# A change to a kernel

A Trainium2 kernel in Tile. Each change is traced through the code before it is run; then its result is given, and at the end why.

## The inputs

From the reference program:

~~~python
D_MODEL = 1024
BATCH = 1
SEQ = 1024
DEPTH = 2
CHUNK = 64
Q_BLOCK = 128
N_MIXERS = 2
N_HEADS = 16
HEAD_DIM = 64
D_ATT = N_HEADS * HEAD_DIM
SSM_GROUP = 16
D_SSM = D_MODEL
N_GROUPS = D_SSM // SSM_GROUP
STATE = 64
_FF_RAW = -(-8 * D_MODEL // 3)
D_FF = -(-_FF_RAW // 256) * 256
N_FOX = (DEPTH + 1) // 2
N_S5 = DEPTH // 2
EPS = 1e-6
DT_MIN = 1e-3
DT_MAX = 1e-1
kernel_name = 'hybrid_fox_s5_sandwich_trunk'
~~~

The reference program's inputs, by name, type and shape:

~~~text
x: float32 [1, 1024, 1024]
fox_w_in: float32 [1, 1024, 4112]
fox_b_f: float32 [1, 16]
fox_q_gain: float32 [1, 64]
fox_k_gain: float32 [1, 64]
fox_w_out: float32 [1, 1024, 1024]
s5_w_in: float32 [1, 1024, 1024]
s5_log_dt: float32 [1, 64]
s5_lam_re: float32 [1, 64, 64]
s5_lam_im: float32 [1, 64, 64]
s5_b_re: float32 [1, 64, 64, 16]
s5_b_im: float32 [1, 64, 64, 16]
s5_c_re: float32 [1, 64, 16, 64]
s5_c_im: float32 [1, 64, 16, 64]
s5_d: float32 [1, 1024]
s5_w_glu: float32 [1, 1024, 1024]
s5_w_out: float32 [1, 1024, 1024]
mix_pre_gain: float32 [2, 1024]
mix_post_gain: float32 [2, 1024]
ffn_pre_gain: float32 [2, 1024]
ffn_post_gain: float32 [2, 1024]
ffn_w_gate: float32 [2, 1024, 2816]
ffn_w_up: float32 [2, 1024, 2816]
ffn_w_down: float32 [2, 2816, 1024]
~~~

## The kernel

This version passes the check below. Parts that the changes do not touch are left out, as marked.

~~~python
import math
from contextlib import ExitStack, nullcontext
import concourse.bass as bass
import concourse.tile as tile
from concourse import mybir
from concourse.masks import make_identity
from concourse._compat import with_exitstack
F32 = mybir.dt.float32
F32R = mybir.dt.float32r
AF = mybir.ActivationFunctionType
ALU = mybir.AluOpType
P = 128
D = 1024
NT = 8
NH = 16
HD = 64
FF = 2816
NF = FF // P
EPS = 1e-6
FAR = 1e30
NPG = 38
LNEXP = 'natural_log_exp_and_others'
MAGIC = 1.5 * 2.0 ** 23
PROJ = (0, 1)
AHEAD = 30
GP = 0
AX = 1.0
PTB = (2,)
PVB = (3,)
def f32(ap):
    return ap.bitcast(F32)
class Rings:
    def __init__(self, tc, pool, n):
        self.pool, self.n, self.uid, self.r = pool, n, 0, {}
    def set(self, **rings):
        for k, v in rings.items():
            self.r[k] = [list(v), 0]
    def widen(self, ring, pg):
        l, k = self.r[ring][0], self.r[ring][1] % len(self.r[ring][0])
        self.set(**{ring: l[k:k + 1] + [pg] + l[k + 1:] + l[:k]})
    def __call__(self, ring, shape=(P, D), dt=F32):
        r = self.r[ring]
        pg = r[0][r[1] % len(r[0])]
        r[1] += 1
        self.uid += 1
        return self.pool.tile(list(shape), dt, tag=f"p{pg}", name=f"{ring}_{self.uid}")
class Half:
    def __init__(self, parts, hf):
        self.t, self.c = parts, slice(hf * 512, hf * 512 + 512)
    def __getitem__(self, i):
        return self.t[i[1] // 4][:, i[1] % 4, self.c]
class Operands:
    def __init__(self, T):
        self.T, self.F = T, {}
        self.tiles = {n: T.hp.tile([P, 2, 4, 512], F32R, tag="H", name=T.nm(n)) for n in ("B11", "B21", "B22", "T1")}
    def hold(self, n, i):
        if (n, i) not in self.F:
            self.F[n, i] = self.T.R("hold", (P, 4, 256))
        return self.F[n, i]
    def split(self, n, c, src):
        nc, t = self.T.nc, self.tiles[n]
        nc.scalar.copy(t[:, 0, :, c], src)
        nc.vector.tensor_sub(t[:, 1, :, c], src, f32(t[:, 0, :, c]))
    def put(self, xn, tb, banks):
        T, nc = self.T, self.T.nc
        V = nc.vector
# ... lines 67 to 83 left out
    def late(self, n):
        V, F = self.T.nc.vector, self.F
# ... lines 86 to 98 left out
    def __call__(self, n, k):
        t = self.tiles[n]
        if isinstance(t, list):
            return t[0][k // 2][:, k % 2], t[1][k // 2][:, k % 2]
        return t[:, 0, k], t[:, 1, k]
def weave(*streams):
    st = [[g, 0.0, max(t, 1e-6)] for g, t in streams]
    while st:
        s = min(st, key=lambda e: e[1] / e[2])
        try:
            s[1] += next(s[0])
        except StopIteration:
            st.remove(s)
def run(g):
    for _ in g:
        pass
def chain(*gs):
    for g in gs:
        yield from g
class Trunk:
    def __init__(self, ctx, tc, A, out):
        self.tc, self.nc, self.A, self.out = tc, tc.nc, A, out
        nc = self.nc
        mk = lambda name, bufs, **k: ctx.enter_context(tc.tile_pool(name=name, bufs=bufs, **k))
        self.cst = mk("cst", 1)
        self.hp = mk("hp", 4)
        self.pp = mk("pp", 1)
        self.sm = mk("sm", 4)
        self.sq = mk("sq", 1)
        self.ps = mk("ps", 1, space=bass.MemoryType.PSUM).tile([P, 8 * 512], F32, name="ps")
        self.nS, self.slots = 0, (0, 2)
# ... lines 130 to 132 left out
        self.R.set(raw=[0, 1, 2], wh=[3, 4], wl=[5, 6])
        self.B = {}
        c = self.cst
        self.ident = c.tile([P, P], F32, name="ident")
        make_identity(nc, self.ident)
        nc.scalar.preload_act_table_set("sqrt_and_others")
        self.eps = c.tile([P, 1], F32, name="eps")
        nc.vector.memset(self.eps, EPS)
        self.one = c.tile([P, 1], F32, name="one")
# ... lines 142 to 145 left out
    def nm(self, s):
        self.uid += 1
        return f"{s}{self.uid}"
    def S(self, name, shape=(P, D)):
        self.nS += 1
        return self.bank(self.slots[self.nS % len(self.slots)], 2, shape)
    def bank(self, i, n, shape):
        m = 1
        for x in shape[1:]:
            m *= x
        ps = self.ps[:, i * 512:i * 512 + m]
        if len(shape) == 3:
            ps = ps.rearrange("p (a b) -> p a b", b=shape[2])
        elif len(shape) == 4:
            ps = ps.rearrange("p (a b c) -> p a b c", b=shape[2], c=shape[3])
        return ps
    def pb(self, ring, shape=(P, 512)):
        r = self.B.setdefault(ring, [0])
        bank = ring[r[0] % len(ring)]
        r[0] += 1
        return self.bank(4 + bank, 1, shape)
    def small(self, name, shape=(P, 1)):
        return self.sm.tile(list(shape), F32, tag=name, name=self.nm(name))
    def dram(self, name, shape):
        return self.dr.tile(list(shape), F32, tag=name, name=name)
    def bcast(self, v, n, parts=P):
        return bass.AP(tensor=v.tensor, offset=v.offset, ap=[[0, parts], [1, n]])
    def plan(self, *items):
        self.W += items
    def _load(self, i):
        if i < len(self.W) and i == len(self.loaded) and self.W[i][3] in self.done:
            src, shape = self.W[i][:2]
            raw = self.R(self.W[i][5] if len(self.W[i]) > 5 else "raw", shape)
            self.sp = self.nc.sync.dma_start(raw, src)
            self.loaded.append(raw)
# ... lines 181 to 197 left out
    def split(self, h, l, src):
        with self.tc.high_priority(-100):
            self.hop = self.hcopy(h, src)
            self.lop = self.lsub.tensor_sub(l, src, f32(h))
    def take(self, ahead=1):
        i = self.taken
        self.taken += 1
        for j in range(i, i + 1 + ahead):
            self._cut(j)
        return self.cut[i]
    def cols(self, W, col):
        return (W[:, col:col + P].rearrange("(k p) n -> p k n", p=P), (P, 8, P), ("wh", "wl"), None, None)
    def rows(self, W, row, rings):
        return (W[row:row + P, :], (P, D), rings, None, None)
    def mm3(self, ps, lh, ll, rh, rl, start, stop):
        mm = self.nc.tensor.matmul
        mm(ps, lh, rh, start=start, stop=False)
        mm(ps, lh, rl, start=False, stop=False)
        mm(ps, ll, rh, start=False, stop=stop)
    def fm(self, ps, w, hT, half, step=4):
        wh, wl = w
        h, l = hT[half]
        for k in range(8):
            self.mm3(ps, wh[:, k, :], wl[:, k, :], h[:, k, :], l[:, k, :], k == 0, k == 7)
            if k % step == step - 1:
                yield 0.65 * step
    def new_hT(self):
        return [tuple(self.hp.tile([P, 8, 512], F32R, tag="H", name=self.nm("hT")) for _ in range(2))
                for _ in range(2)]
    def rstd(self, src, junk, part=None, out=None):
        nc = self.nc
        V = nc.vector
# ... lines 230 to 237 left out
        V.tensor_scalar(t, v, rr, rr, op0=ALU.mult, op1=ALU.mult)
        V.tensor_scalar(rr, t, 1.5, rr, op0=ALU.add, op1=ALU.mult)
        return rr
    def halfsum(self, junk, src, names=None):
        s = slice(0, 512)
        t = [self.small(f"sp{i}") if names is None else self.sq.tile([P, 1], F32, tag=f"{names}{i}", name=self.nm("sq"))
             for i in range(3)]
        self.nc.scalar.activation(junk[:, s], src[:, s], AF.Square, accum_out=t[0])
        for o, a, b in ((t[1], 1.0 / D, EPS), (t[2], -0.5 / D, -0.5 * EPS)):
            self.nc.vector.tensor_scalar(o, t[0], a, b, op0=ALU.mult, op1=ALU.add)
        return t[1:]
    def norm(self, src, gain, out, pool=False, junk=None):
        nc = self.nc
        if junk is not None:
            nc.gpsimd.tensor_mul(out, src, gain)
        rr = self.rstd(src, out if junk is None else junk)
        if pool:
            if junk is None:
                nc.gpsimd.tensor_mul(out, src, gain)
            self.poolop = nc.gpsimd.tensor_scalar(out, out, rr, 1.0, op0=ALU.mult, op1=ALU.mult)
        else:
            nc.vector.scalar_tensor_tensor(out, src, rr, gain, op0=ALU.mult, op1=ALU.mult)
    def to_fm(self, xn, hl, banks):
        nc = self.nc
        for k0 in (0, 4):
            ps = self.pb(banks, (P, 4, P))
            for k in range(4):
                nc.tensor.transpose(ps[:, k, :], xn[:, (k0 + k) * P:(k0 + k + 1) * P], self.ident)
            h, l = hl(k0)
            nc.scalar.copy(h, ps)
            nc.vector.tensor_sub(l, ps, f32(h))
    def hT_dst(self, hT, tb):
        h, l = hT[tb // 4]
        c = (tb % 4) * P
        return lambda k0: (h[:, k0:k0 + 4, c:c + P], l[:, k0:k0 + 4, c:c + P])
    def gain(self, ring, v):
        g = self.R(ring)
        self.nc.sync.dma_start(g, self.bcast(v, D))
        return g
    def fox_setup(self):
        nc, A, c = self.nc, self.A, self.cst
        self.bones = c.tile([P, P], F32R, name="bones")
# ... lines 280 to 282 left out
        self.cmask = c.tile([P, P], F32, name="cmask")
# ... lines 284 to 287 left out
        for nm_, s in (("fox_q_gain", -HD ** -0.5), ("fox_k_gain", 1.0)):
            t = c.tile([P, 1], F32, name=nm_ + "c")
# ... lines 290 to 295 left out
        self.bf = c.tile([NH, 1], F32, name="bf")
# ... lines 297 to 299 left out
        raw = self.R("wr", (P, 8, NH))
# ... lines 301 to 324 left out
    def forget_sum(self):
        nc = self.nc
        z, t1, ones = self.fgt
        nc.scalar.activation(t1, z, AF.Abs)
        nc.scalar.activation(t1, t1, AF.Exp, scale=-1.0)
        nc.scalar.activation(t1, t1, AF.Ln, bias=self.one[0:NH])
        nc.vector.scalar_tensor_tensor(t1, z, 0.0, t1, op0=ALU.min, op1=ALU.subtract)
        nc.vector.tensor_tensor_scan(z, ones, t1, 0.0, op0=ALU.mult, op1=ALU.add)
        nc.sync.dma_start(self.csum, z)
    def quarter(self, ps, w, hT, c):
        wh, wl = w
        h, l = hT[0]
        s = slice(256 * c, 256 * c + 256)
        for n, (a, b) in enumerate(((wh, h), (wl, h), (wh, l))):
            for k in range(8):
                self.nc.tensor.matmul(ps[:, s], a[:, k, :], b[:, k, s], start=n == k == 0, stop=n == 2 and k == 7)
            yield 0.9
    def qk_first(self, ws, hT, sts, begin):
        for st in sts:
            st["p"] = [self.R(f"p{i}", dt=F32R) for i in st["pages"]]
        ps = [self.pb(self.proj) for _ in ws]
        for p, w in zip(ps, ws):
            run(self.quarter(p, w, hT, 0))
            next(begin)
        for p, w, st in zip(ps, ws, sts):
            yield from self.quarter(p, w, hT, 1)
            self.qk_out(p, 0, st)
    def qk_proj(self, w, hT, hf, st):
        if "p" not in st:
            st["p"] = [self.R(f"p{i}", dt=F32R) for i in st["pages"]]
        ps = self.pb(self.proj)
        yield from self.fm(ps, w, hT, hf)
        self.qk_out(ps, hf, st)
    def qk_out(self, ps, hf, st):
        nc = self.nc
        X, Y = st[hf] = self.R("pt", (P, 2, 512)), self.R("pt", (P, 2, 512), F32R)
        with self.tc.high_priority(AHEAD):
            nc.scalar.copy(X[:, 1], ps)
            nc.vector.tensor_mul(X[:, 0], X[:, 1], X[:, 1])
        nc.scalar.copy(Y[:, 0], X[:, 0])
        nc.vector.tensor_sub(Y[:, 1], X[:, 0], f32(Y[:, 0]))
    def qk_norm(self, which, hf, st):
        nc = self.nc
        X, Y = st[hf]
# ... lines 369 to 395 left out
        def tr(hf):
            p2 = self.pb(self.proj, (P, 4, 2, HD))
            for i in range(4):
                tb = hf * 4 + i
                nc.tensor.transpose(p2[:, i].rearrange("p a b -> p (a b)"), vf[:, tb * P:tb * P + P], self.ident)
            nc.scalar.copy(vt[hf][:, :, :, 0:HD], p2)
            nc.vector.tensor_sub(vt[hf][:, :, :, HD:P], p2, f32(vt[hf][:, :, :, 0:HD]))
# ... lines 403 to 466 left out
    def attend(self, c, o):
# ... lines 468 to 470 left out
        def load_bias(h):
            An[h] = self.R("An")
            nc.sync.dma_start(An[h], self.bcast(self.csum[h:h + 1, :], D))
        def scores(h, qb):
# ... lines 475 to 481 left out
            for c0 in range(0, nk, 512):
                c1 = min(c0 + 512, nk)
                nc.tensor.matmul(ps[:, c0:c1], qh[:, qs], k[:, c0:c1], start=True, stop=False)
                nc.tensor.matmul(ps[:, c0:c1], ql[:, qs], k[:, c0:c1], start=False, stop=True)
            with self.tc.high_priority(AHEAD):
                m = self.small("mx")
                nc.vector.tensor_tensor_reduce(out=ps[:, :nk], in0=ps[:, :nk], in1=An[h][:, :nk], op0=ALU.add, op1=ALU.min,
                                               scale=1.0, scalar=3e38, accum_out=m)
            p = Pt[h, qb] = self.R("Pt")
# ... lines 491 to 497 left out
        def sums(hp, heads):
            n = 8 * heads
            p2, r, x = self.pb(PTB, (P, P))[0:n], self.small("ri", (16, P))[0:n], self.R("RI")
            nc.tensor.transpose(p2, rs[hp].rearrange("p a b -> p (a b)")[:, 0:n], self.ident)
            nc.vector.reciprocal(r, p2)
            nc.sync.dma_start(self.ri_d[hp][0:n], r)
            for i in range(heads):
                nc.sync.dma_start(x[i * 64:i * 64 + 64], self.bcast(self.ri_d[hp][i * 8:i * 8 + 8], D, 64))
            ri[hp] = x
        def transposes(h, qb):
# ... lines 508 to 512 left out
            for g in range(0, qb + 1, 4):
                n = min(4, qb + 1 - g)
                if g:
                    yield 0.11 * 4
# ... lines 517 to 523 left out
        def values(h, j):
            h2, vt = h % 2, c[h // 2]["v"]
            if h2 == 0 and j == 3:
                o[h // 2] = self.R("o")
            r = slice(h2 * 64, h2 * 64 + 64)
# ... lines 529 to 538 left out
            if j % 2 == 0:
                d = o[h // 2][r, (j // 2) * 512:(j // 2) * 512 + 512]
                nc.scalar.copy(d, pv[h][64 - h2 * 64:128 - h2 * 64])
                nc.vector.tensor_add(d, d, pv[h][r])
                if j == 0 and h < NH - 1 and (h2 or h == NH - 2):
                    s = slice(0, P if h2 else HD)
                    nc.gpsimd.tensor_mul(o[h // 2][s], o[h // 2][s], ri.pop(h // 2)[s])
        load_bias(0)
        for i in range(len(units) + 3):
            hp = min(i, len(units) - 1) // 16
            if i < len(units):
                h, qb = units[i]
                if qb == 7:
                    yield 0.0, hp
                scores(h, qb)
                if qb == 2 and h + 1 < NH:
                    load_bias(h + 1)
                yield 0.16 * (qb + 1), hp
            if 1 <= i <= len(units):
# ... lines 558 to 560 left out
                yield 0.11 * (qb % 4 + 1), hp
                if qb == 0 and h < NH - 1 and (h % 2 or h == NH - 2):
                    sums(h // 2, 1 + h % 2)
            if i >= 3 and (i - 3) % 2 == 1:
                h, qb = units[i - 3]
                values(h, qb // 2)
                yield 0.22 * (qb + 1), hp
    def fox(self, hT, og_d, begin, outr):
        c = [{} for _ in range(8)]
        o = [None] * 8
        weave((self.qkv(hT, c[0], 0, begin), 9.0), (begin, 4.0))
        self.proj = PROJ
        self.R.set(pt=list(range(25, 29)))
        att = self.attend(c, o)
        held = [next(att)]
        def until(hp):
            while held and held[0][1] <= hp:
                yield held[0][0]
                held.clear()
                for x in att:
                    held.append(x)
                    break
        for hp in range(8):
            if hp == 7:
                a, f, b = self.qkp
                pages = f + [15, 16, 29, 33] + a + b + [17, 18, 19]
                self.R.set(woh=pages[0::2], wol=pages[1::2], **outr)
            fill = [self.pre_out(4)] if hp == 7 else [self.qkv(hT, c[hp + 1], hp + 1)]
            if hp:
                fill.insert(GP, self.gate(hp - 1, o, hT, og_d))
            weave((until(hp), 28.5 * AX), (chain(*fill), 34.0 * (hp < 7) + 10.4 * (hp > 0)))
        run(self.gate(7, o, hT, og_d))
    def pre_out(self, n):
        self.wo_pre = []
        for _ in range(n):
            self.wo_pre.append(self.take())
            yield 2.0
    def out_proj(self, xload, gpost, gpre, x_d, order, ops, start):
        nc, R = self.nc, self.R
        ws = self.wo_pre
        act = self.take()
        while len(ws) < 8:
            ws.append(self.take())
        g1, g2 = self.gain("gn", gpost), self.gain("gn", gpre)
        lo, hi = slice(0, 512), slice(512, D)
        def after(tb, ps):
            x, y = R("x"), R("y")
            nc.sync.dma_start(x, xload(tb))
            self.norm(ps, g1, y)
            nc.vector.tensor_add(x, x, y)
            nc.sync.dma_start(x_d[:, tb, :], x)
            y = R("y")
            self.norm(x, g2, y)
            return y
        def after_halves(tb, ps):
            stt = nc.vector.scalar_tensor_tensor
            x, y = R("x"), R("y")
            nc.sync.dma_start(x, xload(tb))
            sp = self.halfsum(y, ps)
            yield
            rr = self.rstd(ps, y, sp)
            z = R("y")
            for c in (lo, hi):
                stt(y[:, c], ps[:, c], rr, g1[:, c], op0=ALU.mult, op1=ALU.mult)
                nc.vector.tensor_add(x[:, c], x[:, c], y[:, c])
                if c is lo:
                    sp = self.halfsum(z, x)
            nc.sync.dma_start(x_d[:, tb, :], x)
            rr = self.rstd(x, z, sp)
            for c in (lo, hi):
                stt(z[:, c], x[:, c], rr, g2[:, c], op0=ALU.mult, op1=ALU.mult)
            yield z
        pend = []
        for tb in order:
            sh, sl = act if tb == order[0] else self.take()
            ps = self.S("pso")
            last = tb == order[-1]
            seq = [(k, c) for k in range(8) for c in (lo, hi)]
            if last:
                seq, a = [(k, c) for c in (lo, hi) for k in range(8)], after_halves(tb, ps)
            for i, (k, c) in enumerate(seq):
                self.mm3(ps[:, c], sh[:, k, :], sl[:, k, :], ws[k][0][:, c], ws[k][1][:, c], k == 0, k == 7)
                if i == (12 if last else 9) and pend:
                    ops.put(*pend.pop(0), (0, 1, 2, 3))
                if last and i == 7:
                    next(a)
            if not last:
                pend.append((after(tb, ps), tb))
        start()
        y = next(a)
        self.X0 = 2 - self.slots[self.nS % 2]
        return lambda: ops.put(y, tb, (2, 3))
    def ffn_plan(self, i, g_d, extra=()):
        A = self.A
# ... lines 655 to 664 left out
        V, sh, lo, hi, op = self.nc.vector, (P, 2, 512), slice(0, 512), slice(512, 1024), ("wdh", "wdl")
        def rows(r):
            return (Wd[r * P:r * P + P, :], (P, D), None, None, None)
        def sums(first, second):
            def cut(raw):
                b = self.cut[-1]
                t, h, l = self.R("t"), self.R("wdh", sh, F32R), self.R("wdl", sh, F32R)
                if second:
                    V.tensor_sub(t[:, hi], b[:, hi], b[:, lo])
                    V.tensor_sub(t[:, lo], raw[:, hi], t[:, hi])
                    V.tensor_sub(t[:, hi], raw[:, lo], t[:, lo])
                else:
                    V.tensor_sub(t[:, lo], raw, b[:, hi])
                    V.tensor_sub(t[:, hi], b[:, hi], b[:, lo])
                self.split(h, l, t.rearrange("p (a c) -> p a c", a=2))
                return h, l
            return cut
        def ga(x, k0=None):
            src = g_d[x][k0].rearrange("p (a c) -> p a c", a=2) if x < 3 else g_d[3][k0:min(k0 + 2, n)].rearrange("k p c -> p k c")
            m = src.shape[1]
            self.plan((src, (P, m, 512), ("gh", "gl"), None, None, "gr"))
# ... lines 686 to 694 left out
        for p in range(0, n, 2):
            ga(3, p)
            src = W2[p:min(p + 2, n), :, 1, hi].rearrange("k q c -> q k c")
            self.plan((src, (P, src.shape[1], 512), op, None, None))
    def gate_up(self, B, g_d, beside=iter(()), when=lambda p, s: False):
        nc, R = self.nc, self.R
        V = nc.vector
        n = NF // 2
        raws, S, E, Z, U = {}, {}, {}, {}, {}
        def load(p, m):
            if p < n:
                raws[p, m] = [self.take(0) for _ in range(2)]
        def split(ring, names, key, src):
            if ring == "a2":
                t = R("a2", (P, 2, 4, P), F32R)
                h, l = t[:, 0], t[:, 1]
            else:
                h, l = R(ring + "h", (P, 8, P), F32R), R(ring + "l", (P, 8, P), F32R)
            nc.scalar.copy(h, src)
            V.tensor_sub(l, src, f32(h))
            for i, x in enumerate(names):
                s = slice(4 * i, 4 * i + 4)
                E[key + (x,)] = h[:, s], l[:, s]
        def e1(p, m):
            if p != 1:
                split("a", ("A11", "A12"), (p, m), raws[p, m][0])
        def sa(p, m):
            r1, r2 = raws[p, m]
            t = S[p, m] = R("S", (P, 8, P))
            V.tensor_add(t[:, 0:4], r2[:, 0:4], r2[:, 4:8])
            V.tensor_sub(t[:, 4:8], t[:, 0:4], r1[:, 0:4])
            split("a", ("S1", "S2"), (p, m), t)
        def sb(p, m):
            t, r2 = raws[p, m]
            V.tensor_sub(t[:, 0:4], t[:, 0:4], r2[:, 0:4])
            V.tensor_sub(t[:, 4:8], t[:, 4:8], S.pop((p, m))[:, 4:8])
            split("a", ("S3", "S4"), (p, m), t)
        def e4(p, m):
            split("a2", ("A22",), (p, m), raws.pop((p, m))[1][:, 4:8])
        def mm(p, m, a, b, bank, start):
            h, l = E.pop((p, m, a))
            for k in range(4):
                bh, bl = B(b, k)
                for i, (x, y) in enumerate(((h, bh), (h, bl), (l, bh))):
                    nc.tensor.matmul(bank, x[:, k], y, start=start and k == i == 0, stop=True, skip_group_check=True)
        lo, hi = slice(0, 512), slice(512, 1024)
        prep = {2: lambda p: sa(p, 1), 3: lambda p: sb(p, 0), 4: lambda p: (e4(p, 0), load(p + 1, 0)),
# ... lines 742 to 758 left out
        for p, s in order:
# ... lines 760 to 764 left out
            if s == 0:
                zs[p] = [[R(r)] for r in ("s", "ez" if p == 1 and "ez" in R.r else "up")]
                if p == 1:
                    R.r.pop("ez", None)
# ... lines 769 to 772 left out
            def silu(m, x, src=None):
                if not m:
                    nc.scalar.activation(x, x if src is None else src, AF.Silu)
            def times(i, c, by=None):
                s, u = z[0][i][:, c], z[1][i][:, c]
                V.tensor_mul(s, s, u if by is None else by)
# ... lines 779 to 781 left out
            X, Y, Q = (bank[i, m] for i in "XYZ")
# ... lines 783 to 807 left out
                times(0, hi)
                g0, g1, q0, q1 = *z[0], *z[1]
                V.tensor_add(q0[:, hi], g0[:, hi], g1[:, hi])
                V.tensor_sub(q0[:, lo], g0[:, lo], g0[:, hi])
                nc.sync.dma_start(g_d[0][p][:, lo], g0[:, lo])
                nc.sync.dma_start(g_d[1][p][:, hi], g1[:, hi])
                nc.sync.dma_start(g_d[2][p], q0)
            elif s == 13:
                V.tensor_sub(q1[:, lo], q0[:, hi], g0[:, lo])
                V.tensor_sub(q1[:, hi], g1[:, lo], q1[:, lo])
                nc.sync.dma_start(g_d[0][p][:, hi], g1[:, lo])
                nc.sync.dma_start(g_d[1][p][:, lo], q1[:, lo])
                nc.sync.dma_start(g_d[3][p], q1[:, hi])
            if (p, s) == (n - 1, 9):
                for i in range(self.taken, self.taken + 4):
                    self._load(i)
            if (p, s) == (1, 1):
                end()
            if (p, s) in ((1, 2), (1, 3), (0, 4)):
                B.late(f"T{s}")
            if p == 1 and s < 4:
                continue
            if s in prep and (p + 1 < n or s < 7):
                prep[s](p)
            elif s == 7:
                e4(p, 1)
            if p == 0 and s > 11:
                prep[s - 10](1)
            if when(p, s):
                next(beside, None)
        yield
    def down(self, finish, begin=lambda tb, m: None, beside=iter(()), steps=((),) * 3, extra=0, last=3,
             within=lambda tb: None, behind=None):
        nc, R = self.nc, self.R
        V = nc.vector
        n = NF // 2
        lo, hi = slice(0, 512), slice(512, 1024)
        m = {tb: R("m") for tb in (4, 5, 6, 7, 0, 1, 2, 3)}
        X, Y = ([self.bank(2 * tb + i, 1, (P, 512)) for tb in range(4)] for i in (0, 1))
        def mm(bank, g, w, j, tb, start):
            t = slice(tb * P, tb * P + P)
            for i, (x, y) in enumerate(((g[0], w[0]), (g[0], w[1]), (g[1], w[0]))):
                nc.tensor.matmul(bank, x[:, j, t], y[:, j], start=start and i == 0, stop=True, skip_group_check=True)
        out = ()
        for ph in range(3):
            for p in range(n):
                g = self.take()
                if ph:
                    self.take()
                w = self.take()
                for tb in range(4):
                    mm(X[tb], g, w, 0, tb, p == ph == 0)
                    mm(Y[tb], g, w, 1, tb, p == 0)
                if ph == 0 and p < extra:
                    self.take()
                if (ph, p) == (2, n // 2):
                    for tb in range(4):
                        begin(tb, m[tb])
                if p in steps[ph]:
                    with ExitStack() as st:
                        for i in out:
                            st.enter_context(self.tc.issue_after(i.ins))
                        next(beside, None)
            with self.tc.high_priority(AHEAD):
                for tb in range(4):
# ... lines 873 to 885 left out
        for i, grp in enumerate([[j] for j in js[:-last]] + [js[-last:]]):
            t, a = self.taken, 2 if behind else 1
            ops = [(self.take(a), self.take(a)) for j in grp]
            if behind and len(grp) > 1:
                behind(m, t)
            for tb in range(4):
                for j, (g, w) in zip(grp, ops):
                    for k in range(min(2, n - 2 * j)):
                        mm(Y[tb], g, w, k, tb, False)
                if len(grp) > 1:
# ... lines 896 to 899 left out
    def exp(self, x, out, tmp):
        V = self.nc.vector
        n, r, q = tmp(), tmp(), tmp()
        V.tensor_scalar(r, x, -87.3, 88.7, op0=ALU.max, op1=ALU.min)
        V.tensor_scalar(n, r, 1.0 / math.log(2.0), MAGIC, op0=ALU.mult, op1=ALU.add)
        V.tensor_scalar_sub(n, n, MAGIC)
        V.tensor_scalar(n, n, -126.0, 127.0, op0=ALU.max, op1=ALU.min)
        hi = 0.693359375
        V.scalar_tensor_tensor(r, n, -hi, r, op0=ALU.mult, op1=ALU.add)
        V.scalar_tensor_tensor(r, n, hi - math.log(2.0), r, op0=ALU.mult, op1=ALU.add)
        V.tensor_scalar_mul(q, r, 1.0 / 5040)
        for k in (720, 120, 24, 6, 2, 1):
# ... lines 912 to 915 left out
        V.scalar_tensor_tensor(q, q, 1.0, e, op0=ALU.add, op1=ALU.mult)
        V.scalar_tensor_tensor(out, x, -87.3, q, op0=ALU.is_ge, op1=ALU.mult)
    def s5_small(self):
        nc, A, c, R = self.nc, self.A, self.cst, self.R
        V = nc.vector
        tt, ts, stt = V.tensor_tensor, V.tensor_scalar, V.scalar_tensor_tensor
        rw = R("s5t0", (32, 8, P))
        cnt = [4]
        def tmp2():
            cnt[0] += 1
            return rw[:, cnt[0] - 1, 0:2]
# ... lines 927 to 931 left out
        self.exp(dt, dt, tmp2)
        dtb = dt[:, :, None].to_broadcast([32, 2, HD])
        for i in range(2):
            V.tensor_mul(rw[:, 2 + i].rearrange("a (b p) -> a b p", b=2), rw[:, i].rearrange("a (b p) -> a b p", b=2), dtb)
# ... lines 936 to 941 left out
        def tmp():
            used[0] += 1
            return w[:, used[0] - 1]
        L = [tmp() for _ in range(4)]
# ... lines 946 to 953 left out
        m8 = self.m8 = c.tile([P, 32], F32, name="m8")
        tt(m8, mag, mag, op=ALU.mult)
        tt(m8, m8, m8, op=ALU.mult)
        tt(m8, m8, m8, op=ALU.mult)
        yield
        hpi = c.tile([P, 1], F32, name="hpi")
        V.memset(hpi, math.pi / 2)
        ang, n, r = (w[:, 8 + 3 * i:11 + 3 * i] for i in range(3))
        sn, cs = w[:, 17], w[:, 18]
        used[0] = 19
        for i, k in enumerate((1.0, 8.0, 128.0)):
            V.tensor_scalar_mul(ang[:, i], th, k)
        C1 = 6.28125
        C2 = math.floor((2 * math.pi - C1) * 2 ** 20) / 2 ** 20
        C3 = 2 * math.pi - C1 - C2
        LIM = 3.141592
        ts(n, ang, 1.0 / (2 * math.pi), MAGIC, op0=ALU.mult, op1=ALU.add)
        V.tensor_scalar_sub(n, n, MAGIC)
        for k, (x, o) in zip((C1, C2, C3), ((ang, r), (r, r), (r, r))):
            stt(o, n, -k, x, op0=ALU.mult, op1=ALU.add)
        ts(r, r, LIM, -LIM, op0=ALU.min, op1=ALU.max)
        nc.scalar.activation(sn, r[:, 0], AF.Sin)
        nc.scalar.activation(cs, r[:, 0], AF.Abs)
        nc.scalar.activation(cs, cs, AF.Sin, bias=hpi, scale=-1.0)
        pw = R("pw", (P, 2, 9, 32))
        self.braw = R("s5w0", (P, 2, 32, 16))
        for i, k in enumerate(("s5_b_re", "s5_b_im")):
            nc.sync.dma_start(self.braw[:, i], A[k][0].rearrange("(a b) p c -> (b p) a c", b=2))
        Pre, Pim = pw[:, 0], pw[:, 1]
        self.ph, R2 = R("R1", (P, 2, 32, 16)), R("R2", (P, 1024))
        self.bs = R2[:, 512:640].rearrange("p (q g m) -> p q g m", q=4, g=2)
        self.rr5, self.g5 = R2[:, 896:904], R2[:, 904:912]
        self.dd = R2[0:16, 640:768].rearrange("p (a b) -> p a b", b=16)
        v = A["mix_pre_gain"][1]
        nc.sync.dma_start(self.g5, bass.AP(tensor=v.tensor, offset=v.offset, ap=[[1, P], [P, 8]]))
        V.memset(Pre[:, 0], 1.0)
        V.memset(Pim[:, 0], 0.0)
        tt(Pre[:, 1], mag, cs, op=ALU.mult)
        tt(Pim[:, 1], mag, sn, op=ALU.mult)
        X = self.ph.rearrange("p i a n -> p n (i a)")
        V.memset(X[:, 0], 0.0)
        V.tensor_copy(X[:, 1], r[:, 1:3].rearrange("p i a -> p (i a)"))
        self.mpi = c.tile([P, 2], F32, name="mpi")
        V.memset(self.mpi[:, 0:1], -math.pi)
        V.memset(self.mpi[:, 1:2], -math.pi / 2)
        kk = R("s5t2", (P, 2, 16, 32))
        def powers(X, top):
            n = 1
            while n < top:
                c_ = min(n, top - n)
                self.cmul(X[:, 0, n + 1:n + 1 + c_], X[:, 1, n + 1:n + 1 + c_], X[:, 0, 1:1 + c_], X[:, 1, 1:1 + c_],
                          X[:, 0, n:n + 1].to_broadcast([P, c_, 32]), X[:, 1, n:n + 1].to_broadcast([P, c_, 32]),
                          kk[:, 0, :c_], kk[:, 1, :c_])
                n += c_
        yield
        powers(pw, 8)
        yield
        n, N = 1, kk.rearrange("p i n a -> p (i n a)").rearrange("p (n m) -> p n m", m=64)
        while n < 15:
            c_ = min(n, 15 - n)
            x, q = X[:, n + 1:n + 1 + c_], N[:, :c_]
            tt(x, X[:, 1:1 + c_], X[:, n:n + 1].to_broadcast([P, c_, 64]), op=ALU.add)
            ts(q, x, 1.0 / (2 * math.pi), MAGIC, op0=ALU.mult, op1=ALU.add)
            V.tensor_scalar_sub(q, q, MAGIC)
            stt(x, q, -C1, x, op0=ALU.mult, op1=ALU.add)
            stt(x, q, C1 - 2 * math.pi, x, op0=ALU.mult, op1=ALU.add)
            ts(x, x, LIM, -LIM, op0=ALU.min, op1=ALU.max)
            n += c_
            if n == 8:
                yield
        z = self.z = c.tile([P, 2, 32], F32, name="z5")
        u1, u2, u3, nre = tmp(), tmp(), tmp(), tmp()
        ar, ai = Pre[:, 1], Pim[:, 1]
        tt(u1, lre, lre, op=ALU.mult)
        tt(u2, lim, lim, op=ALU.mult)
        tt(u1, u1, u2, op=ALU.add)
        V.reciprocal(u1, u1)
        V.tensor_scalar_add(nre, ar, -1.0)
        for o, (a1, b1, a2, b2), op in ((0, (nre, lre, ai, lim), ALU.add), (1, (ai, lre, nre, lim), ALU.subtract)):
            tt(u2, a1, b1, op=ALU.mult)
            tt(u3, a2, b2, op=ALU.mult)
            tt(u2, u2, u3, op=op)
            tt(z[:, o], u2, u1, op=ALU.mult)
        self.pw = pw
    def cmul(self, ore, oim, xr, xi, yr, yi, k1, k2):
        tt = self.nc.vector.tensor_tensor
        tt(k1, xr, yr, op=ALU.mult)
        tt(k2, xi, yi, op=ALU.mult)
        tt(ore, k1, k2, op=ALU.subtract)
        tt(k1, xr, yi, op=ALU.mult)
        tt(k2, xi, yr, op=ALU.mult)
        tt(oim, k1, k2, op=ALU.add)
    def s5_params(self):
        nc, A, R = self.nc, self.A, self.R
        yield from self.s5_small()
        yield
        braw, kk = self.braw, R("s5w1", (P, 2, 32, 16))
        nc.vector.tensor_scalar_mul(braw[:, 1], braw[:, 1], -1.0)
        self.bb = R("bb", (P, 2, 32, 16))
        zr, zi = (self.z[:, i, :, None].to_broadcast([P, 32, 16]) for i in range(2))
        self.cmul(self.bb[:, 0], self.bb[:, 1], braw[:, 0], braw[:, 1], zr, zi, kk[:, 0], kk[:, 1])
        craw = [R(f"s5w{i}", (P, 8, 2, HD)) for i in range(2)]
        for i, k in enumerate(("s5_c_re", "s5_c_im")):
            for d in range(2):
                nc.sync.dma_start(craw[i][:, :, d], A[k][0].rearrange("(t g) c p -> (g c) t p", g=8))
        self.cc = R("cc", (P, 2, 32, 16))
        for i in range(2):
            yield
            ps = self.S("psC", (P, 8, P))
            for t in range(8):
                nc.tensor.transpose(ps[:, t], craw[i][:, t].rearrange("p d s -> p (d s)"), self.ident)
            for d in range(2):
                r = slice(d * 64, d * 64 + 64)
                nc.scalar.copy(self.cc[r, i].rearrange("p (t a) c -> p t a c", t=8),
                               ps[r].rearrange("p t (a b c) -> p t a b c", b=2, c=16)[:, :, :, d])
        yield
        self.T_d, self.rot_d, self.cp_d = (self.dram(n, [8, P, D]) for n in ("T_d", "rot_d", "cp_d"))
        self.KT_d = self.dram("KT_d", [8, 16, D])
        sh, G = (P, 4, 8, 16), nc.gpsimd
        half = [slice(i * 64, i * 64 + 64) for i in range(2)]
        def finish(ch, bp):
            ps = self.S("psT", (P, 4, 2, P))
            for q in range(4):
                for i in range(2):
                    nc.tensor.transpose(ps[:, q, i], bp[:, i, q].rearrange("p j c -> p (j c)"), self.ident)
            T = R("s5w1", (P, D))
            nc.scalar.copy(T, ps.rearrange("p a b c -> p (a b c)"))
            nc.sync.dma_start(self.T_d[ch], T)
        bp = None
        for ch in range(8):
# ... lines 1084 to 1096 left out
            nc.sync.dma_start(dd.rearrange("p a b -> p (a b)"),
                              bass.AP(tensor=v.tensor, offset=v.offset + ch * P, ap=[[0, 16], [1, P]]))
            G.tensor_mul(dd, dd, self.ident[0:16, None, 0:16].to_broadcast([16, 8, 16]))
            yield
            with self.tc.issue_after(self.sp.ins):
# ... lines 1102 to 1106 left out
            KT = R("s5w1", (16, 4, 2, P))
            for gi in range(2):
                nc.scalar.copy(KT[:, :, gi], pk[gi * 64:gi * 64 + 16])
            KT = KT.rearrange("p q g n -> p (q g) n")
# ... lines 1111 to 1119 left out
    def s5_rot(self):
        act, sh = self.nc.scalar.activation, (P, 4, 8, 16)
        mpi, hpi = self.mpi[:, 0:1], self.mpi[:, 1:2]
        for ch in range(8):
            pr = slice(4 * ch, 4 * ch + 4)
            x, y = self.R("rx", sh), self.R("ry", (P, 2) + sh[1:])
            with self.tc.high_priority(-150):
                self.nc.vector.tensor_tensor(x, self.ph[:, 0, pr, None, :].to_broadcast(sh),
                                             self.ph[:, 1, pr, 0:8, None].to_broadcast(sh), op=ALU.add)
                act(y[:, 0], x, AF.Abs)
                act(y[:, 1], x, AF.Abs, bias=hpi)
# ... lines 1131 to 1137 left out
    def pwr(self, i, o, pr):
        return self.pw[:, i, o:o + 8, pr].rearrange("p n a -> p a n")[:, :, :, None].to_broadcast((P, 4, 8, 16))
    def coef(self, X, i, pr):
        return X[:, i, pr, None, :].to_broadcast((P, 4, 8, 16))
    def prod(self, eng, out, x1, y1, x2, y2, op, k):
        eng.tensor_tensor(out, x1, y1, op=ALU.mult)
        eng.tensor_tensor(k, x2, y2, op=ALU.mult)
        eng.tensor_tensor(out, out, k, op=op)
    def s5_tables(self, ch):
# ... lines 1147 to 1158 left out
        M, KT = self.M[ch % 3], self.KT_d[ch].rearrange("p (g n) -> p g n", n=P)
# ... lines 1160 to 1162 left out
    def s5_states(self, ch):
        nc, R = self.nc, self.R
        V = nc.vector
# ... lines 1166 to 1174 left out
        E = [self.pb((0, 1), (P, 4, P)) for _ in range(2)]
# ... lines 1176 to 1190 left out
        for i in range(2):
            for q in range(4):
                V.tensor_tensor_scan(k[:, i, q], self.m8[:, 4 * ch + q:4 * ch + q + 1].to_broadcast([P, P]), Z[:, i, q],
                                     0.0, op0=ALU.mult, op1=ALU.add)
        yield 0.1
        S = R("S5", (P, 4, 2, P))
        V.memset(S[:, :, :, 0:1], 0.0)
        a, b_ = slice(0, P - 1), slice(1, P)
        for i, op in enumerate((ALU.subtract, ALU.add)):
            W = R("W", (P, 2, 4, P))
# ... lines 1201 to 1207 left out
    def in_turn(self):
        return self.tc.issue_after(self.pe.ins) if self.pe else nullcontext()
    def s5_out(self, ch, yT):
# ... lines 1211 to 1213 left out
        Y = R("Y", (P, 8, P))
        py = [self.pb((2, 3), (P, 4, P)) for _ in range(2)]
# ... lines 1216 to 1234 left out
    def s5_w_in_cut(self, k):
        def cut(raw):
            if k == 0:
                self.wi5 = self.new_hT()
            for hf in range(2):
                h, l = self.wi5[hf]
                s = raw[:, hf * 512:hf * 512 + 512]
                self.nc.scalar.copy(h[:, k], s)
                self.nc.gpsimd.tensor_sub(l[:, k], s, f32(h[:, k]))
        return cut
# ... lines 1245 to 1272 left out
    def s5_mix(self, fill):
# ... lines 1274 to 1276 left out
        self.slots = (0,)
        def step(d, ch, n=1):
            for _ in range(n):
                if ch in d:
                    next(d[ch], None)
        tab = {ch: self.s5_tables(ch) for ch in range(1, 8)}
        def fills(n):
            for _ in range(n):
                next(fill, None)
        step(st, 0, 3)
        fills(1)
# ... lines 1288 to 1293 left out
        for ch in range(8):
            if ch in (0, 2):
                for p in parts:
                    p.append(self.hp.tile([P, 4, D], F32R, tag="H", name=self.nm("yT")))
            out = self.s5_out(ch, yT)
            step(st, ch + 1)
            if ch == 7:
                with self.in_turn():
                    next(gl)
            if ch == 0:
                fills(1)
                step(tab, 2)
                fills(1)
                step(tab, 2)
            next(out)
            if ch == 2:
                fills(2)
# ... lines 1311 to 1313 left out
            if ch + 2 < 8:
                st[ch + 2] = self.s5_states(ch + 2)
                step(st, ch + 2)
            next(out)
            step(tab, ch + 3)
            step(st, ch + 1)
# ... lines 1320 to 1326 left out
            if ch == 5:
                gl = self.glu_start(yT)
                next(gl)
            step(st, ch + 2)
            step(st, ch + 1)
            next(out, None)
            next(out, None)
            step(tab, ch + 3)
        return yT
    def glu_start(self, yT):
        self.R.set(wh=[19, 20], wl=[21, 22])
        self.glu0 = {}
        def start(f, ps):
            w = self.take(1 - f)
            self.glu0[f] = [(p, self.fm(p, w, yT, hf, 2)) for hf, p in enumerate(ps)]
            for _ in range(2):
                for p, g in self.glu0[f]:
                    next(g)
        ps = self.S("pglu", (P, 2, 512))
        self.slots = (2 - self.slots[self.nS % 2],)
        start(0, [ps[:, 0], ps[:, 1]])
        yield
        for p, g in self.glu0[0]:
            next(g)
        start(1, [self.pb((0, 1)) for _ in range(2)])
        yield
    def glu(self, yT, gs_d):
        nc, R = self.nc, self.R
        self.slots = (0, 2)
# ... lines 1356 to 1380 left out
def trunk(ctx: ExitStack, tc: tile.TileContext, A, out):
    T = Trunk(ctx, tc, A, out)
# ... lines 1383 to 1388 left out
    def wo(W, k):
        return T.rows(W, k * P, ("woh", "wol"))
    def act_plan(src, name, order=range(8)):
        def cut(tb):
            def f(raw):
                h, l = R("wh", (P, 8, P), F32R), R("wl", (P, 8, P), F32R)
                T.split(h[:, 0:7], l[:, 0:7], raw)
                T.split(h[:, 7], l[:, 7], T.lastk[:, tb])
                return h, l
            return f
        return [(src[0:7 * P, tb * P:tb * P + P].rearrange("(k p) n -> p k n", p=P), (P, 7, P), cut(tb), name + "6",
                  name) for tb in order]
# ... lines 1401 to 1421 left out
    OUTR = dict(woh=rg(7, 15), wol=rg(15, 23), x=[23, 24], y=[25, 26, 27], gn=[28, 29, 30])
    EARLY = dict(eh=[15, 17], el=[16, 18])
    OUT0 = dict(x=[23, 24], y=[25, 26, 27],
                gn=[21, 22], ogk=[32])
    R.set(pw=[29], R1=[30], R2=[31], s5t0=[34], s5t1=[32], s5t2=[28], s5w0=[34], s5w1=[32], fx=[4, 17], fj=[6],
          ih=[7, 8, 14, 17, 27, 19, 21, 23], il=[16, 15, 18, 10, 3, 20, 22, 24], U=[13, 9, 11, 12, 0, 1, 2, 5], bb=[28],
          cc=[33], cp=[34, 37, 14], T=[33, 35, 8], M=[30, 16, 18], rot=[29, 36, 15], u=[25, 13, 9], Z=[4], k=[6],
# ... lines 1429 to 1432 left out
    hT = T.new_hT()
    g0 = []
    def first_norm(tbs, banks):
        for tb in tbs:
            pool = tb in (5, 7)
            T.norm(xs[tb], g0[0] if pool else gps, ys[tb], pool, R("j") if pool else None)
            T.to_fm(ys[tb], T.hT_dst(hT, tb), banks)
            yield 1.0
    xs, ys = {}, {}
    R.set(j=[36, 37], grow=[37])
    gps, grow, v = T.bank(0, 2, (P, D)), R("grow", (1, D)), A["mix_pre_gain"][0]
    nc.sync.dma_start(grow, bass.AP(tensor=v.tensor, offset=v.offset, ap=[[D, 1], [1, D]]))
    ones = T.cst.tile([1, P], F32, name="ones")
    nc.vector.memset(ones, 1.0)
    for c in (0, 512):
        nc.tensor.matmul(gps[:, c:c + 512], ones, grow[:, c:c + 512], start=True, stop=True)
    for tb in range(8):
        xs[tb], ys[tb] = R("x"), R("y")
        nc.sync.dma_start(xs[tb], x0[tb * P:tb * P + P, :])
        if tb == 1:
            T._load(0)
        if tb == 3:
            T._load(1)
        if tb == 5:
            g0.append(T.gain("gn", A["mix_pre_gain"][0]))
    T.fox_setup()
    run(first_norm(range(0, 2), (2, 3, -2, -1)))
    T.fox(hT, og_d, first_norm(range(2, 8), (2, 3, -2, -1)), OUT0)
    xr = x0.rearrange("(p b) d -> p b d", b=8)
    R.set(hold=[28, 30, 31, 34, 36, 37], t1=[20], ah=[3, 4, 20], al=[5, 6, 21], er=[29, 32])
    first = {0: (8, 10, 12), 1: (5, 6, 8, 10, 12), 2: (5, 8, 12)}
    B = Operands(T)
    gu = T.gate_up(B, g_d[0], T.s5_params(), lambda p, s: s in first.get(p, (5, 12)))
    end = T.out_proj(lambda tb: xr[:, tb, :], A["mix_post_gain"][0], A["ffn_pre_gain"][0], x1_d, turns, B, lambda: next(gu))
    orr = out[0].rearrange("(p b) d -> p b d", b=8)
    gp = []
    ys = {}
    def fin0(tb, m):
        if not gp:
            gp.append(T.gain("s", A["ffn_post_gain"][0]))
        x = R("fx")
        nc.sync.dma_start(x, x1_d[:, tb, :])
        rr = T.rstd(m, R("fj"))
        nc.vector.scalar_tensor_tensor(m, m, rr, gp[0], op0=ALU.mult, op1=ALU.mult)
        nc.vector.tensor_add(m, x, m)
        nc.sync.dma_start(x2_d[:, tb, :], m)
        ys[tb] = m, T.rstd(m, R("fj"), out=T.rr5[:, tb:tb + 1])
    R.set(ops=rg(7, 14) + [19] + rg(15, 19), a2=[36, 37], S=[23, 24], s=[26, 27, 25], up=[22, 35], gr=[7, 8], t1=[32], ez=[33], **EARLY)
    T.slots = (4,)
    gu.send(end)
    T.slots = (0, 2)
    R.set(t=[15, 16], gh=[9, 37, 3], gl=[10, 36, 18], wdh=[11, 12, 35, 28], wdl=[13, 5, 29, 32], m=rg(19, 27), s=[27], rx=[4], ry=[33, 34])
    ins = {}
    def s5_in(tb, ahead=False):
        ins[tb] = T.s5_in(tb, *ys[tb], (0, 512, 1024) if tb > 3 else (0, 256, 512, 768, 1024), ahead)
        next(ins[tb])
    def within0(tb):
        if tb < 2:
            s5_in(4 + tb, True)
    T.down(fin0, beside=T.s5_rot(), steps=(range(2, 8), (), range(10)), extra=8, within=within0)
    T.U = [R("U", (P, 8, 8, 16)) for _ in range(8)]
# ... lines 1494 to 1496 left out
    for tb, nx in zip((4, 5, 6, 7, 0, 1, 2, 3), (7, 0, 1, 2, 3)  + (None,) * 3):
        next(ins[tb])
        if nx is not None:
            s5_in(nx)
    yT = T.s5_mix(next(ins[tb]) for tb in (4, 0, 1, 2, 3, 5, 6, 7, 0, 1, 2, 3, 0, 1, 2, 3))
    R.set(raw=[0, 1, 2], **OUTR)
    T.glu(yT, gs_d)
    R.set(hold=[31, 32, 33, 35, 36, 37], t1=[30], ah=[3, 4, 20], al=[5, 6, 21], er=[22, 13])
    B = Operands(T)
    gu = T.gate_up(B, g_d[1])
    end = T.out_proj(lambda tb: x2_d[:, tb, :], A["mix_post_gain"][1], A["ffn_pre_gain"][1], x3_d, turns, B, lambda: next(gu))
    R.set(ops=rg(7, 14) + [19] + rg(15, 19), a2=[22, 28], S=[23, 24, 25], s=[26, 27, 29], up=[30, 34, 31], gr=[32, 33],
          t1=[29], **EARLY)
# ... lines 1510 to 1513 left out
    def begin1(tb, m):
        if not gp1:
            gp1.append(T.gain("s", A["ffn_post_gain"][1]))
            with T.tc.issue_after(T.hop.ins):
                nc.scalar.preload_act_table_set("sqrt_and_others")
        part[tb] = T.halfsum(R("j"), m, f"sq{tb}")
    def fin1(tb, m):
        x, y = R("x"), R("y")
        nc.sync.dma_start(x, x3_d[:, tb, :])
        for c in (slice(0, 512), slice(512, D)):
            (nc.vector if c.start else nc.gpsimd).tensor_mul(y[:, c], m[:, c], gp1[0][:, c])
        rr = T.rstd(m, R("j"), part[tb])
        for s in (slice(0, 512), slice(512, D)) if tb == 3 else (slice(0, D),):
            nc.vector.scalar_tensor_tensor(x[:, s], y[:, s], rr, x[:, s], op0=ALU.mult, op1=ALU.add)
            nc.sync.dma_start(orr[:, tb, s], x[:, s])
    def rest1(m, t):
        V, tbs = nc.vector, range(4, 8)
        xs = [R("x") for _ in tbs]
        ss, rt, v, rr, w = (T.sq.tile([P, 4], F32, tag=f"rs{i}", name=T.nm("rs")) for i in range(5))
        def after(*items, dve=True):
            st = ExitStack()
            for k in items:
                st.enter_context(T.tc.issue_after(T.ops[t + k][dve]))
            return st
# ... lines 1538 to 1554 left out
_INS = ['x', 'fox_w_in', 'fox_b_f', 'fox_q_gain', 'fox_k_gain', 'fox_w_out', 's5_w_in', 's5_log_dt', 's5_lam_re',
        's5_lam_im', 's5_b_re', 's5_b_im', 's5_c_re', 's5_c_im', 's5_d', 's5_w_glu', 's5_w_out', 'mix_pre_gain',
        'mix_post_gain', 'ffn_pre_gain', 'ffn_post_gain', 'ffn_w_gate', 'ffn_w_up', 'ffn_w_down']
_OUTS = [((1, 1024, 1024), 'float32')]
def kernel(**inputs):
# ... lines 1560 to 1566 left out
    for name in _INS:
        a = _np.ascontiguousarray(inputs[name])
        arrays[f"in_{name}_dram"] = a
        args[name] = nc.dram_tensor(f"in_{name}_dram", a.shape, _mybir.dt.from_np(a.dtype), kind="ExternalInput").ap()
    outs = []
    for i, (shape, dtype) in enumerate(_OUTS):
        dt = _mybir.dt.from_np(_np.dtype(dtype))
        outs.append(nc.dram_tensor(f"out_{i}_dram", shape, dt, kind="ExternalOutput").ap())
# ... lines 1575 to 1579 left out
~~~

## The check

Each version is built for the chip and then run in the instruction-level simulator with its race detector on. The run must end, and the outputs must be finite and agree with the reference within bounds. A version can fail by a data race, a semaphore race, a deadlock, NaN or inf, wrong values, a read of memory that it has not written, or a refusal by the build. The simulator fills memory that was never written with NaN and refuses most reads of bytes that still belong to an earlier tile. Tile gives a tile its slot at its first write; tiles of one tag take their slots in the order in which the code first writes them, while other ready work may be reordered; a deadlock over slots is found when the kernel is built.

## Change 1, to the kernel above

~~~diff
--- before.py
+++ after.py
@@ -835,6 +835,8 @@
                 prep[s - 10](1)
             if when(p, s):
                 next(beside, None)
+            if s == 8 and p > 3:
+                next(self.phases, None)
         yield
     def down(self, finish, begin=lambda tb, m: None, beside=iter(()), steps=((),) * 3, extra=0, last=3,
              within=lambda tb: None, behind=None):
@@ -1005,22 +1007,26 @@
                           X[:, 0, n:n + 1].to_broadcast([P, c_, 32]), X[:, 1, n:n + 1].to_broadcast([P, c_, 32]),
                           kk[:, 0, :c_], kk[:, 1, :c_])
                 n += c_
+        pin = self.tc.keep_in_program_order
+        def phases():
+            N = kk.rearrange("p i n a -> p (i n a)").rearrange("p (n m) -> p n m", m=64)
+            for n in (1, 2, 4, 8):
+                c_ = min(n, 15 - n)
+                x, q = X[:, n + 1:n + 1 + c_], N[:, :c_]
+                pin(tt(x, X[:, 1:1 + c_], X[:, n:n + 1].to_broadcast([P, c_, 64]), op=ALU.add))
+                ts(q, x, 1.0 / (2 * math.pi), MAGIC, op0=ALU.mult, op1=ALU.add)
+                V.tensor_scalar_sub(q, q, MAGIC)
+                if n > 2:
+                    yield
+                stt(x, q, -C1, x, op0=ALU.mult, op1=ALU.add)
+                stt(x, q, C1 - 2 * math.pi, x, op0=ALU.mult, op1=ALU.add)
+                ts(x, x, LIM, -LIM, op0=ALU.min, op1=ALU.max)
+                if n > 1:
+                    yield
+        self.phases = phases()
         yield
         powers(pw, 8)
         yield
-        n, N = 1, kk.rearrange("p i n a -> p (i n a)").rearrange("p (n m) -> p n m", m=64)
-        while n < 15:
-            c_ = min(n, 15 - n)
-            x, q = X[:, n + 1:n + 1 + c_], N[:, :c_]
-            tt(x, X[:, 1:1 + c_], X[:, n:n + 1].to_broadcast([P, c_, 64]), op=ALU.add)
-            ts(q, x, 1.0 / (2 * math.pi), MAGIC, op0=ALU.mult, op1=ALU.add)
-            V.tensor_scalar_sub(q, q, MAGIC)
-            stt(x, q, -C1, x, op0=ALU.mult, op1=ALU.add)
-            stt(x, q, C1 - 2 * math.pi, x, op0=ALU.mult, op1=ALU.add)
-            ts(x, x, LIM, -LIM, op0=ALU.min, op1=ALU.max)
-            n += c_
-            if n == 8:
-                yield
         z = self.z = c.tile([P, 2, 32], F32, name="z5")
         u1, u2, u3, nre = tmp(), tmp(), tmp(), tmp()
         ar, ai = Pre[:, 1], Pim[:, 1]
@@ -1046,7 +1052,6 @@
     def s5_params(self):
         nc, A, R = self.nc, self.A, self.R
         yield from self.s5_small()
-        yield
         braw, kk = self.braw, R("s5w1", (P, 2, 32, 16))
         nc.vector.tensor_scalar_mul(braw[:, 1], braw[:, 1], -1.0)
         self.bb = R("bb", (P, 2, 32, 16))
@@ -1460,7 +1465,7 @@
     T.fox(hT, og_d, first_norm(range(2, 8), (2, 3, -2, -1)), OUT0)
     xr = x0.rearrange("(p b) d -> p b d", b=8)
     R.set(hold=[28, 30, 31, 34, 36, 37], t1=[20], ah=[3, 4, 20], al=[5, 6, 21], er=[29, 32])
-    first = {0: (8, 10, 12), 1: (5, 6, 8, 10, 12), 2: (5, 8, 12)}
+    first = {0: (8, 10, 12), 1: (5, 6, 8, 10), 2: (5, 8, 12)}
     B = Operands(T)
     gu = T.gate_up(B, g_d[0], T.s5_params(), lambda p, s: s in first.get(p, (5, 12)))
     end = T.out_proj(lambda tb: xr[:, tb, :], A["mix_post_gain"][0], A["ffn_pre_gain"][0], x1_d, turns, B, lambda: next(gu))
~~~

### Trace

1. The diff, hunk by hunk.
 - `gate_up`: after the `beside` step, `if s == 8 and p > 3: next(self.phases, None)`. This adds DVE work inside the weave.
 - `s5_small`: the `while n < 15` loop over X (a view of `self.ph`, ring `R1`) and N (a view of `kk`, ring `s5t2`) becomes a generator `phases()`. The generator is stored in `self.phases`, with each `tt` add passed to `tc.keep_in_program_order`. The in-loop `yield` disappears.
 - `s5_params`: one `yield` after `s5_small` goes, just ahead of `braw`, `s5w1` and `bb`.
 - `first[1]` loses step 12, so there is one `beside` call fewer.

2. Does the generator do the same arithmetic? The old n sequence is n=1, c_=1; n=2, c_=2; n=4, c_=4; n=8, c_=7; then n=15 stops. The new tuple (1, 2, 4, 8) with `min(n, 15 - n)` gives c_ of 1, 2, 4, 7. X indices reach n+c_ = 15, inside 16. N is kk's 1024 floats seen as 16 rows of 64, and at most 7 are used. The operands are fp32 SBUF on VectorE, as before. The values are equal.

3. Are there enough calls to finish? The pieces end at yields: n=1 together with n=2 (first yield), n=4 first half, n=4 second half, n=8 first half, n=8 second half. Five calls carry all the work. NF is 22, so n in `gate_up` is 11 and p > 3 means p = 4..10, seven calls at s == 8. Only p == 1 has a `continue`, and that for s < 4. The work ends at p = 8, before `T.down(..., beside=T.s5_rot())` reads `self.ph`. In layer 1's `gate_up` the generator is exhausted and `next(..., None)` does nothing. `order` itself is left out, but every (p, 8) is needed by the passing `when` steps.

4. Is `self.phases` set before p = 4, s = 8? It is set in the call that follows the `m8` yield. The `beside` calls before that point are 3 for p = 0 (8, 10, 12), 4 for p = 1 (5, 6, 8, 10), 3 for p = 2, 2 for p = 3, 1 for p = 4 (s 5): 13. The three printed yields of `s5_small` come far inside that; a few more may sit in the lines left out. The attribute exists.

5. Does X[:, 1] survive? `V.tensor_copy(X[:, 1], ...)` is emitted before the generator is created, and X[:, 0] is memset there. The R1 page is 30. The printed rings set before `down` that hold page 30 are `hold` (earlier tiles) and `M`, which belongs to the later tables. Nothing printed takes page 30 over in p = 4..8, so the ph side closes.

6. Now kk. It is `kk = R("s5t2", (P, 2, 16, 32))`. The ring settings in the printed line read `s5t2=[28]` and, further on, `bb=[28]`. `Rings.__call__` uses `tag=f"p{pg}"`, so both are tag `p28`, in `self.pp = mk("pp", 1)`: one slot. Each is 2·16·32·4 = 4096 bytes and fills the page. Before the change, kk's last access (the phase loop) came before the code that writes `self.bb`, which is why sharing worked.

7. When is `bb` written in the new order? After the powers yield, the next `beside` call runs the z code, returns from `s5_small`, and with the `yield` removed runs on into `self.bb = R("bb", ...)` and `self.cmul(self.bb[:, 0], self.bb[:, 1], ...)`. With no hidden yields that is call 4 (p = 1, s = 5). With three hidden yields it is call 7 (p = 1, s = 10). It would have to be after call 13 to fall behind the first `phases` call, which the roughly twenty hidden lines of parameter loading and setup do not suggest. After `bb` the same stream still needs the two C transposes and eight channels out of 26 calls in all, so `bb` must come early. Hence bb's first write precedes, in program order, every `ts(q, ...)` into kk, at p = 4..8.

8. What does Tile do with that? A tile's release depends on all its accessors. kk's accessors now include `ts(q, x, ...)`, `V.tensor_scalar_sub(q, q, MAGIC)` and both `stt(x, q, ...)` of the phases. bb's first write needs the single p28 slot, so it waits for those. This alone is not yet a cycle: the phases read only X and kk, and ready DVE work may be reordered ahead of a waiting `cmul`.

9. Does anything forbid that reordering? `pin(tt(x, X[:, 1:1 + c_], ...))` passes each add through `keep_in_program_order`. By its name, the add cannot be hoisted over the DVE instructions written before it, and those include bb's `cmul`. The `ts` that follows reads x, which that add writes, so it also comes after. The cycle is then: `cmul` into bb waits for kk's release; kk's release waits for `ts(q, ...)`; that waits for the pinned `tt`; the pinned `tt` stays behind `cmul`. The exact rule of this builder call is not printed. If it only ordered pinned adds among themselves, step 8's reordering would leave the kernel buildable.

10. Could it show as corrupt data instead? N is a view of kk's own tile, and accesses are tracked per tile, so overlap of bb with a live kk is prevented by the slot wait and not silently allowed. A race or wrong values are less likely than the build reporting a slot deadlock.

11. Remaining places. Removing one entry of `first` while dropping two yields leaves the stream one call ahead of before, so the tables still finish. `s5w1`'s page 32 is used in the same order as before. `powers(pw, 8)` uses kk before bb, unchanged.

12. Weighing: the arithmetic, call counts and X lifetime hold. The one fault is kk kept alive past bb in the one-slot tag p28, with adds pinned behind bb's writes. The forecast is a deadlock over the slot when the kernel is built; the remaining doubt is the reach of the pin.

Verdict before the run: it deadlocks (chance of passing: 12 in 100).

### Result

The version deadlocked.

~~~text
DeadlockException: Deadlock detected!
Tile fx_1331_11833 (needed by I-11834, InstDMACopy from kernel.py::1479) is waiting for a slot of tag 'p17' of pool 'pp' (bufs=1); all of that tag's slots are held by ops_748_7170.
Tile M_1398_12293 (needed by I-12294, InstMemset from kernel.py::1163) is waiting for a slot of tag 'p30' of pool 'pp' (bufs=1); all of that tag's slots are held by R1_775_7458.
Tile s5w0_787_7569 (needed by I-7571, InstDMACopy from kernel.py::1063) is waiting for a slot of tag 'p34' of pool 'pp' (bufs=1); all of that tag's slots are held by s5w0_774_7455.
Tile raw_805_7762 (needed by I-7763, InstDMACopy from kernel.py::179) is waiting for a slot of tag 'p0' of pool 'pp' (bufs=1); all of that tag's slots are held by raw_771_7423.
Tile gr_1048_10268 (needed by I-10269, InstDMACopy from kernel.py::179) is waiting for a slot of tag 'p7' of pool 'pp' (bufs=1); all of that tag's slots are held by ops_736_7113.
Tile ah_798_7720 (needed by I-7722, InstTensorCopy from kernel.py::713) is waiting for a slot of tag 'p4' of pool 'pp' (bufs=1); all of that tag's slots are held by ah_783_7528.
Tile s5w1_788_7570 (needed by I-7573, InstDMACopy from kernel.py::1063) is waiting for a slot of tag 'p32' of pool 'pp' (bufs=1); all of that tag's slots are held by s5w1_785_7560.
Tile bb_786_7562 (needed by I-7565, InstTensorTensor from kernel.py::1048) is waiting for a slot of tag 'p28' of pool 'pp' (bufs=1); all of that tag's slots are held by s5t2_777_7470.
Tile ah_800_7740 (needed by I-7742, InstTensorCopy from kernel.py::713) is waiting for a slot of tag 'p20' of pool 'pp' (bufs=1); all of that tag's slots are held by ah_790_7604.
Tile raw_835_8066 (needed by I-8067, InstDMACopy from kernel.py::179) is waiting for a slot of tag 'p1' of pool 'pp' (bufs=1); all of that tag's slots are held by raw_806_7764.
[cut]
~~~

## Trying a fix

Steps 6 to 9 found it: `bb_786_7562` waits for `p28`, held by `s5t2_777_7470`, which is `kk`. The late `phases` need scratch outside that page. `R2[:, 0:448]` suits: its printed views start at column 512, and `rr5` keeps the tile alive into `fin0`.

~~~diff
--- before.py
+++ after.py
@@ -1010,5 +1010,5 @@
         pin = self.tc.keep_in_program_order
         def phases():
-            N = kk.rearrange("p i n a -> p (i n a)").rearrange("p (n m) -> p n m", m=64)
+            N = R2[:, 0:448].rearrange("p (n m) -> p n m", m=64)
             for n in (1, 2, 4, 8):
                 c_ = min(n, 15 - n)
~~~

After the patch `kk` ends with `powers(pw, 8)`, before the first write of `bb`, so `p28` is released. Seven rows of 64 need exactly 448 columns, and each `q` is written before it is read. No page is added. The remaining risks are a left-out reader of `self.ph` before the phases finish, and an unprinted effect of the pinned adds; both look small. Chance of passing: 88 in 100.

The patched version passed the check.

The patched version passed, which confirms that the shared page was the fault; it was not run on a chip. The patch cures the fault: deferral, `pin` calls and call schedule all stay, no order is added, and only idle columns of `R2` are used up. The run shows no harm from left-out readers of `self.ph`, but does not isolate the pin's part. The printed code shows no second place to mend.

## Why change 1 failed

The deciding rule is from the statement of the check: Tile gives a tile its slot at its first write, and a deadlock over slots is found at build. Where a tag has one slot, the earlier tile's last use must be able to run before the later tile's first write. The loop's old place protected these lines: it ran inside `s5_small`, ahead of all of `bb`'s code. How far `keep_in_program_order` reaches is not printed; that it held the adds back is very likely.

On a chip. The build stops while the instructions are being ordered, so no program exists and nothing reaches a chip.

The trace in hindsight. Right, and by the real cause; steps 6 to 9 decided it.

Two remarks are wrong, without effect on the verdict. Step 3 says that every `(p, 8)` is needed by the `when` steps, but for p > 2 `when` asks only for s in (5, 12). `order` is not printed, so the count of steps with s == 8 rests on left-out lines; the passing patched version makes it likely that enough occur. Step 1 places the new work inside the weave, but the printed code drives `gate_up` by `next(gu)` and `gu.send(end)`, not by `weave`.

The counts hold: c_ of 1, 2, 4, 7; five calls of work; 13 `beside` calls before the first phase call, provided that the left-out `order` runs each counted step once and in rising p and s; 4096 bytes each for `kk` and `bb`.

Step 7 rested on a guess about yields in left-out lines, and step 9 on the pin's name. The failing run bears out that `bb` comes before kk's release, and makes the pin's reach likely. Step 5 checked page 30 only among printed rings; the message shows `M` waiting on `R1`, whose release also depends on the stalled phases.

To carry over. When work is deferred into a generator that another loop drives, check whether its scratch tile shares a one-slot tag with a tile first written before the deferred calls, above all where the deferred instructions are pinned in program order.
